# A change to a kernel

A Trainium2 kernel in raw Bass. Each change is traced through the code before it is run; then its result is given, and at the end why.

## The inputs

From the reference program:

~~~python
D_MODEL = 1024
BATCH = 1
SEQ = 512
DEPTH = 1
CHUNK = 64
CONV_CH = D_MODEL
CONV_WIDTH = 31
SG_WIDTH = D_MODEL
SG_HEADS = 8
SG_HEAD_DIM = SG_WIDTH // SG_HEADS
SG_BLOCK = 128
N_GROUPS = 4
EXPERTS_PER_GROUP = 8
N_EXPERTS = N_GROUPS * EXPERTS_PER_GROUP
TOP_K = 2
D_EXPERT = D_MODEL // 2
EXPERT_BLOCK = 256
IN_COLS = 2 * CONV_CH + 2 * SG_WIDTH + 2 * D_MODEL
EPS = 1e-6
N_HEADS_A = 8
HEAD_DIM_A = 64
N_IDX_HEADS = 16
IDX_DIM = 64
TOPK_MAX = 256
N_HEADS_B = 8
QK_NOPE_DIM = 64
QK_ROPE_DIM = 32
V_DIM_B = 64
Q_LORA = 384
KV_LORA = 256
D_MIX = N_HEADS_A * HEAD_DIM_A + N_HEADS_B * V_DIM_B
D_FF = 2816
ROPE_THETA = 10000.0
Q_BLOCK = 128
PROJ_SIZES = (
    N_HEADS_A * HEAD_DIM_A,
    HEAD_DIM_A,
    HEAD_DIM_A,
    N_IDX_HEADS * IDX_DIM,
    IDX_DIM,
    N_IDX_HEADS,
    Q_LORA,
    KV_LORA,
    QK_ROPE_DIM,
)
D_PROJ = sum(PROJ_SIZES)
_drawn_inputs = setup_inputs
def setup_inputs(seed=0):
    out = dict(first_inputs(seed))
    for name, value in second_inputs(seed + 1).items():
        if name != "x":
            out[name + "_2"] = value
    return out
def setup_inputs(seed=0):
    import zlib
    import numpy as np
    out = dict(_drawn_inputs(seed))
    spreads = {}
    factors = {'conv_ln_g': 2.897,
     'sg_ln_g': 3.708,
     'sg_ln_b': 3.307,
     'b_sg': 4.55,
     'b_router_group': 3.818,
     'b_router_expert': 4.312,
     'g_q_lat_2': 5.801,
     'g_kv_lat_2': 3.269,
     'g_ffn2_2': 3.158}
    for name, (base, spread) in spreads.items():
        noise = np.random.default_rng([zlib.crc32(name.encode()), seed]).standard_normal(out[name].shape)
        drawn = base * np.exp(spread * noise) if base else spread * noise
        out[name] = __import__('jax').numpy.asarray(drawn.astype(out[name].dtype))
    for name, factor in factors.items():
        out[name] = (out[name] * factor).astype(out[name].dtype)
    return out
~~~

## The kernel

This version passes the check below. Parts that the changes do not touch are left out, as marked.

~~~python
from contextlib import ExitStack
import numpy as np
import concourse.bass as bass
from concourse import mybir
P = 128
T = 512
TT = T // P
D = 1024
KT = D // P
EPS = 1e-6
CONV_W = 31
PAD = CONV_W - 1
# ... lines 13 to 21 left out
PASSES = (TOP * T) // CAP + EXPERTS
# ... lines 23 to 30 left out
HA, HDA, HI, HB = 8, 64, 16, 8
NOPE, ROPE, VB = 64, 32, 64
# ... lines 33 to 59 left out
K_ID, K_ONE, K_UP, K_RA, K_RB = 0, 128, 256, 384, 512
K_CB = 640
# ... lines 62 to 65 left out
K_SA, K_CBT, K_SB = K_CA + T, K_CA + 2 * T, K_CA + 3 * T
# ... lines 67 to 70 left out
def constants():
# ... lines 72 to 91 left out
        return np.arange(T, dtype=np.float32)[None, :] * inv.astype(np.float32)[:, None]
# ... lines 93 to 95 left out
    rope = ((p >= NOPE) & (p < NOPE + ROPE))[:, None]
# ... lines 97 to 102 left out
def program(nc, A, out):
    with ExitStack() as ctx:
        def sb(name, n, dt=F32):
            return ctx.enter_context(nc.sbuf_tensor(name, [P, n], dt))
        def sem(name):
            return ctx.enter_context(nc.semaphore(name))
# ... lines 109 to 131 left out
        eps_col = eps_t[:, 0:1]
        sq_ = sb("sq", 2 * T)
        junk = sb("unused_squares", T)
# ... lines 135 to 140 left out
        ident, ones = const[:, K_ID:K_ID + P], const[:, K_ONE:K_ONE + P]
# ... lines 142 to 164 left out
        AR = 25600
        with ExitStack() as c1:
            hhi_ = c1.enter_context(nc.sbuf_tensor("h_hi", [P, KT * T], F32R))
            hlo_ = c1.enter_context(nc.sbuf_tensor("h_lo", [P, KT * T], F32R))
            with nc.sbuf_tensor("arena1", [P, AR + 112], F32) as ar1:
                pass
            row_weight, small = ar1[:, AR:AR + PASSES + 4], ar1[:, AR + PASSES + 4:AR + 112]
# ... lines 172 to 184 left out
            with nc.sbuf_tensor("arena3", [P, AR], F32) as ar3:
                pass
        with nc.sbuf_tensor("expert_input", [P, 2 * KT * T], F32) as hx_:
# ... lines 188 to 227 left out
        psum = ctx.enter_context(nc.psum_tensor("psum", [P, 8, T], F32))
# ... lines 229 to 271 left out
        sq_r = sem("square_ready")
        sq_u = sem("square_summed")
        diag_r = sem("row_scales_on_diagonal")
        bc_r = sem("row_scales_summed")
        gain_r = sem("gains_ready")
        std_r = sem("root_ready")
# ... lines 278 to 286 left out
        def dlink(eng, ins):
            chain["d"] += 1
            ins.then_inc(dchain, 1)
            eng.wait_ge(dchain, chain["d"])
        cnt = dict.fromkeys(("sq_act", "sq_pe", "inverse"), 0)
        cnt["rsq"], cnt["rroot"], cnt["mean"] = 5 * TT, TT + 3, 3
        def square(eng, src, gain=1.0):
            if cnt["sq_act"] >= 2:
                eng.wait_ge(sq_u, cnt["sq_act"] - 1)
            eng.activation(sq[:, cnt["sq_act"] % 2, :], src, ACT.Square, scale=gain).then_inc(sq_r, 1)
            cnt["sq_act"] += 1
        def squares(eng, src, tile_wait, n=KT, gain=None):
# ... lines 299 to 301 left out
        def sum_squares(eng, b, n=KT):
            for k in range(n):
                eng.wait_ge(sq_r, cnt["sq_pe"] + 1)
                eng.matmul(psum[:, b, :], ones, sq[:, cnt["sq_pe"] % 2, :], start=(k == 0),
                           stop=(k == n - 1)).then_inc(sq_u, 1)
                cnt["sq_pe"] += 1
        def root(eng, b, width=D):
            eng.wait_ge(sq_u, cnt["sq_act"])
            eng.activation(stat_std[:, :], psum[:, b, :], ACT.Sqrt, bias=eps_col, scale=1.0 / width).then_inc(std_r, 1)
        def inverse(eng):
            cnt["inverse"] += 1
            eng.wait_ge(std_r, cnt["inverse"])
# ... lines 314 to 319 left out
        def turn_half(eng, bt, half, ready=None):
# ... lines 321 to 327 left out
        def turned_high(eng, n, bt, gain, ks):
            for k in ks:
                eng.wait_ge(rows_t, n * KT + k + 1)
                eng.activation(hhi[:, k, :], psum[:, bt + k % 4, :], ACT.Identity, scale=gain[:, k:k + 1]).then_inc(hi_r, 1)
        def turned_low(eng, n, bt, gain, ks):
            for k in ks:
# ... lines 334 to 340 left out
        def square_half(eng, stage, half, ts):
            for t in ts:
                rows_ready(eng, stage, half, t)
                square_row(eng, junk[:, :], rows_tok[:, t, half * HALF:half * HALF + HALF],
                           stat(R_B if half else R_A, t))
        def mean_of_first(eng, squares_):
            eng.wait_ge(rsq_r, squares_)
            eng.tensor_scalar(stat(R_SUM), stat(R_A), 1.0 / D, EPS, ALU.mult, ALU.add).then_inc(mean_r, 1)
        def root_of_halves(eng, means):
            eng.wait_ge(mean_r, means)
            eng.wait_ge(rsq_r, cnt["rsq"])
            for t in range(TT):
                eng.activation(stat(X_SQ, t), stat(R_B, t), ACT.Sqrt, bias=stat(R_SUM, t), scale=1.0 / D).then_inc(rroot_r, 1)
        def on_diagonal(eng, scales, n):
            eng.tensor_tensor(diag.rearrange("p (t q) -> p t q", q=P), ident.unsqueeze(1).to_broadcast([P, TT, P]),
                              scales.unsqueeze(2).to_broadcast([P, TT, P]), ALU.mult).then_inc(diag_r, 1)
        def invert_roots(eng, roots_, n):
# ... lines 358 to 368 stand in the diff
            bt = 4 * ((g + 1) % 2)
            group_read(eng, g - 2)
            for k in range(4):
# ... lines 372 to 378 left out
        def load_chunk(eng, c, slot, src, second=None, n2=0):
# ... lines 380 to 386 left out
        def split_hi(eng, c0, k, i=0, step=0, up=None, n=CN):
# ... lines 388 to 394 left out
        def split_lo(eng, c0, k, i=0, step=0, n=CN):
# ... lines 396 to 403 left out
        def mul_chunk(eng, c0, k, g, kts, xh, xl, first, last, i=0, step=0, ms=range(4)):
# ... lines 405 to 412 left out
        def mul_group(eng, c0, g, xh, xl, i=0, step=0):
# ... lines 414 to 436 left out
        V_SUM, V_MEAN, V_SQ, V_INV, V_OFF = 8, 12, 16, 20, 24
        R_A, R_SUM, R_B = 28, 32, 36
        C_SUM, C_MEAN, C_SQ, C_INV, C_OFF = 40, 44, 48, 52, 56
        def stat(o, t=None):
            return small[:, o:o + TT] if t is None else small[:, o + t:o + t + 1]
# ... lines 442 to 447 left out
        def sp_vectors(sp):
# ... lines 449 to 453 left out
            sp.dma_start(tap_rows[0:CONV_W, :], A["conv_w"][0]).then_inc(vec_in, 16)
        def sp_block1(sp):
            sp.dma_start(const[:, 0:K_UP], A["consts"][:, 0:K_UP]).then_inc(consts_in, 16)
            for t in range(TT):
                sp.dma_start(x_tok[:, t, :], A["x"][0, t * P:(t + 1) * P, :]).then_inc(x_in[t], 16)
# ... lines 459 to 470 left out
            sp.dma_start(wsg_in, A["w_sg"].rearrange("o h q k -> q (o h) k")).then_inc(sg_in, 16)
# ... lines 472 to 474 left out
            sp.dma_start(const[:, K_UP:K_N], A["consts"][:, K_UP:K_N]).then_inc(tables_in, 16)
# ... lines 476 to 478 left out
            with nc.allow_non_contiguous_dma(reason="gains in the order of the gathered rows"):
                for h in range(2):
                    sp.dma_start(row_gain[:, :].rearrange("p (c h) -> p h c", h=2)[:, h, :],
                                 A["norm_ffn_g"].rearrange("o (h p c) -> (o h) p c", h=2, c=4)[h]).then_inc(tables_in, 16)
# ... lines 483 to 486 left out
            for c in range(18, 48):
                load_in(c)
                if c in (20, 24, 28, 32):
                    r = c - 20
                    sp.wait_ge(pad_r, 3)
                    sp.dma_start(y_dram.rearrange("(p r) d -> p r d", p=P)[:, r:r + 4, :],
                                 junk[:, :].unsqueeze(1).to_broadcast([P, 4, HALF])).then_inc(moe["prepared"], 16)
# ... lines 494 to 502 left out
        def pool_block1(pool):
# ... lines 504 to 506 left out
            pool.memset(junk[:, :], 0.0).then_inc(pad_r, 1)
# ... lines 508 to 526 left out
        def pe_block1(pe):
            pe.wait_ge(consts_in, 16)
            pe.wait_ge(mixg_in, 16)
            pe.transpose(psum[:, 7, 0:KT], mix_rows[0:KT, :], ident[0:KT, 0:KT]).then_inc(vec_t, 1)
# ... lines 531 to 663 left out
        def act_block1(act):
            def read_group(g):
# ... lines 666 to 677 left out
                for m in range(4):
                    ins = act.activation(goal[g][:, 4 * (g % 2) + m, :], bank(g, m), kinds[g],
                                         bias=col("b_in", order[g] // P + m))
                ins.then_inc(evac[g % 2], 1)
            def first_taps(g):
                group_read(act, g)
                act.wait_ge(pad_r, 1)
                for c in (2 * g, 2 * g + 1):
                    act.activation(conv[:, c, :], a_pad[:, c, 0:T], ACT.Identity, bias=col("conv_b", c),
                                   scale=conv_w[:, c, 0:1]).then_inc(conv_0, 1)
            def read_rows(dst, i, sum_):
# ... lines 689 to 691 left out
                act.activation(dst[:, t, :], psum[:, b:b + 2, :].rearrange("p b n -> p (b n)"), ACT.Identity,
                               accum_out=stat(sum_, t)).then_inc(rows_r, 1)
            def square_rows(src, i, mean, sum_):
# ... lines 695 to 697 left out
                act.activation(row_squares, src[:, t, :], ACT.Square, bias=stat(mean, t), accum_out=stat(sum_, t)).then_inc(
                    rsq_r, 1)
            def root_rows(n, sum_, dst):
                act.wait_ge(rsq_r, TT + n * TT)
                act.activation(stat(dst), stat(sum_), ACT.Sqrt, bias=eps_col, scale=1.0 / D).then_inc(rroot_r, 1)
            def norm_rows(rows, i, scale, off):
                t = i % TT
                act.wait_ge(rinv_r, TT + i // TT + 1)
                act.activation(rows[:, t, :], rows[:, t, :], ACT.Identity, bias=stat(off, t), scale=stat(scale, t)).then_inc(
# ... lines 707 to 715 left out
            def conv_act(k):
                act.wait_ge(rows_t, 2 * KT + k + 1)
                act.activation(conv[:, k, :], psum[:, k, :], ACT.Silu, bias=col("conv_ln_b", k),
                               scale=col("conv_ln_g", k)).then_inc(c_r, 1)
# ... lines 720 to 722 left out
            act.dma_start(mix_rows[0:KT, :], A["norm_mix_g"].rearrange("o (k p) -> (o k) p", p=P)).then_inc(mixg_in, 16)
            act.wait_ge(eps_r, 1)
            for t in range(TT):
                act.wait_ge(rsq_r, t + 1)
                act.activation(stat(X_INV, t), stat(X_SQ, t), ACT.Sqrt, bias=eps_col, scale=1.0 / D).then_inc(rroot_r, 1)
                act.wait_ge(rinv_r, t + 1)
                act.activation(xn_tok[:, t, :], x_tok[:, t, :], ACT.Identity, scale=stat(X_INV, t)).then_inc(rn_r, 1)
            split_hi(act, C_IN, 0, up=0)
            act.wait_ge(vec_r, 1)
            for k in range(KT):
                act.wait_ge(rows_t, k + 1)
                act.activation(hhi[:, k, :], psum[:, k, :], ACT.Identity, scale=mix_gain[:, k:k + 1]).then_inc(hi_r, 1)
# ... lines 735 to 788 left out
            for t in range(TT):
# ... lines 790 to 793 left out
                act.activation(junk[:, :], x1_tok[:, t, 0:HALF], ACT.Square, accum_out=stat(R_A, t)).then_inc(rsq_r, 1)
        def dve_block1(dve):
            dve.wait_ge(vec_t, 1)
            dve.tensor_copy(mix_gain[:, :], psum[:, 7, 0:KT]).then_inc(vec_r, 1)
            def x_square(t):
                dve.wait_ge(x_in[t], 16)
                dve.tensor_tensor_reduce(out=x_squares[:, t, :], in0=x_tok[:, t, :], in1=x_tok[:, t, :], op0=ALU.mult,
                                         op1=ALU.add, scale=1.0, scalar=0.0, accum_out=stat(X_SQ, t)).then_inc(rsq_r, 1)
            def x_inverse(t):
                dve.wait_ge(rroot_r, t + 1)
                dve.reciprocal(stat(X_INV, t), stat(X_INV, t)).then_inc(rinv_r, 1)
# ... lines 805 to 816 left out
            def read_glu(g):
                dve.wait_ge(w_used, C_IN + 4 * g + 4)
                dve.wait_ge(sig_r, g + 1)
                for m in range(2):
                    k = 2 * g + m
                    ins = dve.scalar_tensor_tensor(out=a_pad[:, k, PAD:APW], in0=bank(g, 2 + m), scalar=col("b_in", k),
# ... lines 823 to 838 left out
            def mean_rows(n, sum_, dst):
                dve.wait_ge(rows_r, n * TT)
                dve.tensor_scalar(stat(dst), stat(sum_), -1.0 / D, None, ALU.mult).then_inc(mean_r, 1)
            def invert_rows(n, inv, mean, off):
                dve.wait_ge(rroot_r, TT + n)
                dlink(dve, dve.reciprocal(stat(inv), stat(inv)))
                dve.tensor_tensor(stat(off), stat(mean), stat(inv), ALU.mult).then_inc(rinv_r, 1)
# ... lines 846 to 866 left out
            def read_gated(g, name, gate_):
                dve.wait_ge(w_used, 4 * g + 4)
                for m in range(4):
                    k = 4 * (g % 2) + m
                    ins = dve.scalar_tensor_tensor(out=gate_[:, k, :], in0=bank(g, m), scalar=col(name, k),
# ... lines 872 to 942 left out
        def residual_rows(dve, stage, half, used, scale=None, ts=range(TT)):
            g = ROWS_G[stage] + half
            for t in ts:
# ... lines 946 to 950 left out
                if scale is None:
                    ins = dve.tensor_tensor(rows, bank(g, t), rows, ALU.add)
                else:
                    ins = dve.scalar_tensor_tensor(out=rows, in0=bank(g, t), scalar=scale, in1=rows, op0=ALU.mult,
# ... lines 955 to 1027 left out
        def sp_moe(sp):
# ... lines 1029 to 1058 left out
            sp.dma_start(sq_[:, :], A["norm_final_g"].rearrange("(o d) -> o d", o=1).to_broadcast([P, D])).then_inc(tables_in, 16)
# ... lines 1060 to 1195 left out
        def act_moe(act):
            for t in range(TT):
                x1_ready(act, 1, t)
                act.wait_ge(rsq_r, 4 * TT + t)
                act.activation(junk[:, :], x1_tok[:, t, HALF:D], ACT.Square, accum_out=stat(R_B, t)).then_inc(rsq_r, 1)
# ... lines 1201 to 1205 left out
            act.activation(stat(R_SUM), stat(R_SUM), ACT.Sqrt, bias=eps_col, scale=1.0 / D).then_inc(rroot_r, 1)
            act.wait_ge(moe["scale"], 1)
            for t in range(TT):
                act.activation(h_tok[:, t, :], x1_tok[:, t, :], ACT.Identity, scale=token_scale[:, t, :]).then_inc(
                    moe["h_tok"], 1)
            act.wait_ge(moe["exp_in"], 2)
            act.activation(ex, ex, ACT.Exp).then_inc(moe["exp"], 1)
# ... lines 1213 to 1228 left out
        def dve_moe(dve):
# ... lines 1230 to 1244 left out
            dve.tensor_tensor(stat(R_SUM), stat(R_A), stat(R_B), ALU.add).then_inc(mean_r, 1)
            dve.wait_ge(rroot_r, TT + 3)
            dve.reciprocal(token_scale.rearrange("p t o -> p (t o)"), stat(R_SUM)).then_inc(moe["scale"], 1)
# ... lines 1248 to 1261 left out
            dve.wait_ge(moe["scale"], 1)
# ... lines 1263 to 1280 left out
            dve.wait_ge(moe["exp"], 1)
# ... lines 1282 to 1312 left out
            for j in range(TOP):
                ins = dve.tensor_tensor(
# ... lines 1315 to 1459 left out
        def sp_ffn(sp, j):
# ... lines 1461 to 1482 left out
            if j:
                sp.dma_start(sq_[:, :], A["g_final_2"].rearrange("(o d) -> o d", o=1).to_broadcast([P, D])).then_inc(
# ... lines 1485 to 1506 left out
        def act_ffn(act, j):
# ... lines 1508 to 1516 left out
            if j == 0:
# ... lines 1518 to 1525 left out
                act.activation(stat(X_INV), stat(X_SQ), ACT.Sqrt, bias=eps_col, scale=1.0 / D).then_inc(rroot_r, 1)
# ... lines 1527 to 1534 left out
                act.activation(stat(V_INV), stat(V_SQ), ACT.Sqrt, bias=eps_col, scale=1.0 / D).then_inc(rroot_r, 1)
# ... lines 1536 to 1641 left out
            if j == 0:
                split_lo(dve, C_MIX, 0, n=NARROW)
                residual_rows(dve, 1, 1, C_DN[0] + 2 * N_UP, 0.5)
        mx = {n: sem("mix_" + n) for n in (
# ... lines 1646 to 1652 stand in the diff
        KK, KV, CKV, CQ = 1, 2, 3, 5
        kz = tiles(ar3[:, 6144:8192])
        w_uq = ar3[:, 8192:10496].rearrange("p (k n) -> p k n", k=3)
        w_uk = ar3[:, 10496:11520].rearrange("p (k n) -> p k n", k=2)
# ... lines 1657 to 1660 left out
        qB = qi
        sc_at = {1: 22784, 2: 23040, 3: 23424}
        sc = {b: ar3[:, o:o + P * (b + 1)] for b, o in sc_at.items()}
        pr = tiles(ar3[:, 23936:25472])
        p_buf = [pr[:, 0, :], pr[:, 1, :], pr[:, 2, :], mixb[:, KK, :]] + [mixb[:, CQ + k, :] for k in range(3)]
        pT_buf = [sq[:, 0, :], sq[:, 1, :], mixb[:, CKV, :], mixb[:, CKV + 1, :]]
        NP, NT = len(p_buf), len(pT_buf)
        neg_max, p_sum, p_inv = (stat_mean[:, o:o + NP] for o in (32, 48, 64))
# ... lines 1669 to 1671 left out
        ropes = [(mixb[:, KK, :], "A"), (mixb[:, KV, :], "B")]
        ropes += [(qi[:, k, :], "A") for k in range(8)] + [(qa[:, k, :], "A") for k in range(4)]
        R_KV, R_QI, R_QA = 2, 2, 10
        rot_of = {"A": const[:, K_RA:K_RA + P], "B": const[:, K_RB:K_RB + P]}
        cos_of = {"A": const[:, K_CA:K_CA + T], "B": const[:, K_CBT:K_CBT + T]}
        sin_of = {"A": const[:, K_SA:K_SA + T], "B": const[:, K_SB:K_SB + T]}
        HQ = NOPE + ROPE
        after_groups = hx_
        q_rope = after_groups[:, 0:1024].rearrange("p (r n) -> p r n", n=T)
# ... lines 1681 to 1686 stand in the diff
        rot_bank = [4, 5] + [0, 1, 2, 3] + [4, 5, 6, 7] + [4, 5, 6, 7]
# ... lines 1688 to 1694 stand in the diff
            return ar3[:, o:o + 2 * P * (b + 1)].rearrange("p (j n) -> p j n", j=2)
        idx_pairs = [(q, b) for q in range(HI // 2) for b in (3, 2, 1)]
        phase_of = [0] * 4 + [4] * 4
        idx_after = {9: (0, 1), 10: (2, 3), 13: (4, 5), 14: (6, 7)}
        N_IDX = len(idx_pairs)
        units = [("B", 2 * q + j, b) for q in range(HB // 2) for b in range(TT) for j in range(2)]
        units += [("A", h, b) for b in range(TT) for h in range(HA)]
        NB = HB * TT
        MO_K = (2, 3, 0, 1)
        part_done = [8 * q + 8 for q in range(4)] + [NB + 8 * TT - 6 + 2 * q for q in range(4)]
        part_at = {8 * q + 16: q for q in range(4)}
        part_at.update({NB + 8 * TT + 2 * q: 4 + q for q in range(3)})
        olo_k = each(olo, 4) + [hlo[:, 4 + k, :] for k in range(4)]
# ... lines 1708 to 1714 stand in the diff
                slot = (C_MIX + k) % RAW
                sp.dma_start(raw[:, slot, :, dst:dst + n], wv[:, 2 * (k % 4):2 * (k % 4) + 2, src:src + n]).then_inc(s, 16)
            with nc.allow_non_contiguous_dma(reason="narrow columns"):
                for k in range(4):
                    sp.wait_ge(w_lo, C_MIX + k - RAW + 1)
                    cols(k, 0, C_KA, 64, w_raw[(C_MIX + k) % RAW])
                    for dst, src, n in ((64, C_KI, 64), (128, C_VA, 64), (192, C_KR, ROPE), (224, C_WI, 2 * HI),
# ... lines 1722 to 1731 left out
            wuq = A["w_uq_2"].rearrange("o (k p) (h f) -> (o k) p h f", p=P, f=HQ)
            for k in range(3):
                sp.dma_start(w_uq[:, k, 0:HB * NOPE].rearrange("p (h f) -> p h f", f=NOPE),
                             wuq[k][:, :, 0:NOPE]).then_inc(mx["w_uq_in"], 16)
                sp.dma_start(w_uq[:, k, HB * NOPE:HB * HQ].rearrange("p (h f) -> p h f", f=ROPE),
                             wuq[k][:, :, NOPE:HQ]).then_inc(mx["w_uq_in"], 16)
            wkv = A["w_ukv_2"].rearrange("o (k p) (h f) -> (o k) p h f", p=P, f=P)
            for k in range(2):
                for part, o in ((w_uk, 0), (w_uv, NOPE)):
                    sp.dma_start(part[:, k, :].rearrange("p (h f) -> p h f", f=NOPE),
# ... lines 1742 to 1744 left out
            wo = A["w_out_2"].rearrange("o (k p) n -> p (o k) n", p=P)
            for g in range(2):
                for k in range(4):
                    load_chunk(sp, C_MO + 4 * g + k, (C_MO + k) % RAW,
                               wo[:, 2 * MO_K[k]:2 * MO_K[k] + 2, CN * g:CN * g + CN])
                    if g == 1 and k == 1:
# ... lines 1751 to 1756 stand in the diff
            if u == 0:
                pe.wait_ge(mx["v_in"], TT)
# ... lines 1759 to 1765 stand in the diff
                pe.wait_ge(at_["max"], u - 1)
            if kind == "B":
                lhs, rhs = qB[0:HQ, h, b * P:b * P + P], kB[0:HQ, h, 0:S]
            else:
                rows = slice(HDA * (h % 2), HDA * (h % 2) + HDA)
# ... lines 1771 to 1779 stand in the diff
            pe.wait_ge(s, n)
            if u >= 2:
                pe.wait_ge(at_["p_t_in"], u - 1)
            for t in range(b + 1):
                mm = pe.transpose(psum[:, 2 + u % 2, t * P:t * P + P], p_buf[u % NP][:, t * P:t * P + P], ident)
            mm.then_inc(at_["p_t"], 1)
        def weigh(pe, u):
            kind, h, b = units[u]
            if kind == "A" and b == 0:
# ... lines 1789 to 1791 left out
            pe.wait_ge(at_["p_t_in"], u + 2)
# ... lines 1793 to 1798 left out
            mm.then_inc(at_["out"], 2)
        def pe_mix(pe):
            first_group(pe, C_MIX, G_MIX, 5, lambda: group_read(pe, G_DN[0] + 1), 2, range(3))
            def rotate_rows(rs):
                group_read(pe, G_MIX + rot_group[rs[0]])
                for r in rs:
                    src, kind = ropes[r]
                    pe.matmul(psum[:, rot_bank[r], :], rot_of[kind], src, start=True, stop=True).then_inc(mx["rot"], 1)
            def turn_kv():
                pe.wait_ge(mx["rope"], R_KV)
                for t in range(TT):
                    mm = pe.transpose(psum[:, 7, t * P:t * P + P], mixb[:, KV, t * P:t * P + P], ident)
                mm.then_inc(mx["kv_t"], 1)
            def index_pair(p):
                q, b = idx_pairs[p]
                S = P * (b + 1)
                if b == 3:
                    pe.wait_ge(mx["rope"], R_QI + q + 1)
                    pe.wait_ge(mx["rot_read"], R_QI + (4 if q < 4 else 8))
                if p >= 2:
                    pe.wait_ge(mx["relu"], p - 1)
                for j in range(2):
                    rows = slice(64 * j, 64 * j + 64)
# ... lines 1822 to 1832 stand in the diff
                    pe.wait_ge(evac[g % 2], seen(g) - 1)
                if c == 8:
                    pe.wait_ge(mx["rot_read"], R_KV)
# ... lines 1836 to 1848 left out
                    rotate_rows(range(6, 10))
                for q in idx_after.get(c, ()):
                    for p in range(3 * q, 3 * q + 3):
# ... lines 1852 to 1857 stand in the diff
                for k in range(2):
                    mm = pe.matmul(psum[:, q, :], w_uk[:, k, q * P:q * P + P], mixb[:, CKV + k, :], start=(k == 0), stop=(k == 1))
                mm.then_inc(mx["nope"], 1)
            rotate_rows(range(R_QA, len(ropes)))
# ... lines 1862 to 1868 left out
            pe.wait_ge(mx["rot_read"], len(ropes))
# ... lines 1870 to 1875 left out
            for q in range(HB // 2):
# ... lines 1877 to 1880 left out
                if q < 2:
                    pe.wait_ge(mx["q_raw"], q + 1)
                    pe.wait_ge(mx["q_in"], 32)
                    pe.matmul(psum[:, 6 + q, :], q_turn, q_rope[:, q, :], start=True, stop=True).then_inc(mx["q_rot"], 1)
# ... lines 1885 to 1904 left out
        def act_mix(act):
# ... lines 1906 to 1918 left out
            def rows_of_kv():
# ... lines 1920 to 1922 left out
                act.activation(wi_tok, kv_ps[:, :, HQ:HQ + HI], ACT.Copy, scale=float(HI * 64) ** -0.5).then_inc(
# ... lines 1924 to 1931 left out
            def square_latents():
                group_read(act, G_MIX + 3)
                act.wait_ge(mx["rope"], R_QA)
                for k in range(5):
                    act.activation(lat_sq[k], mixb[:, (CQ + k) if k < 3 else (CKV + k - 3), :], ACT.Square).then_inc(sq_r, 1)
            def root_latents():
# ... lines 1938 to 1944 stand in the diff
                else:
                    split_hi(act, C_MO, c - 18)
                if c == 6:
# ... lines 1948 to 1956 left out
            for h in range(HB):
                act.wait_ge(mx["nope"], h // 2 + 1)
                half = slice(h % 2 * NOPE, h % 2 * NOPE + NOPE)
# ... lines 1960 to 1963 left out
            for r in range(2):
                act.wait_ge(mx["q"], r + 1)
                act.activation(q_rope[:, r, :], psum[:, 4 + r, :], ACT.Copy).then_inc(mx["q_raw"], 1)
            for h in range(HB):
                act.wait_ge(mx["nope"], (HB + h) // 2 + 1)
                half = slice(h % 2 * NOPE, h % 2 * NOPE + NOPE)
                act.activation(qB[0:NOPE, h, :], psum[half, h // 2, :], ACT.Copy).then_inc(mx["nope_in"], 1)
            def exp(u):
                b = units[u][2]
                act.wait_ge(at_["max"], u + 1)
# ... lines 1974 to 1983 stand in the diff
                if u >= NT:
                    act.wait_ge(at_["out"], u - NT + 1)
                act.activation(pT_buf[u % NT][:, 0:P * (b + 1)], psum[:, 2 + u % 2, 0:P * (b + 1)], ACT.Copy).then_inc(
                    at_["p_t_in"], 1)
            def high(n):
                act.wait_ge(at_["out"], part_done[n])
                act.activation(ohi[:, out_tile(n), :], psum[:, 4 + n % 4, :], ACT.Copy).then_inc(mx["hi"], 1)
            for u in range(len(units) + 5):
                if u >= 5:
# ... lines 1993 to 2000 stand in the diff
            for k in range(SPLIT, 8):
                split_hi(act, C_MO, k)
                if k == 5:
# ... lines 2004 to 2006 left out
        def dve_mix(dve):
            dsts = [ar3[:, 2560:4096], ar3[:, 18688:20736], ar3[:, 20736:22784], ar3[:, 4096:6144], ar3[:, 0:2048]]
            def read_group(g):
                dve.wait_ge(w_used, C_MIX + 4 * g + 4)
                b, n = 4 * ((G_MIX + g) % 2), 4 if g else NARROW // P
                dve.tensor_tensor(tiles(dsts[g]), psum[:, b:b + n, :],
                                  stat_std[:, :].unsqueeze(1).to_broadcast([P, n, T]), ALU.mult).then_inc(
# ... lines 2014 to 2022 left out
            def sine(r):
                kind = ropes[r][1]
                dve.wait_ge(mx["rot"], r + 1)
                if r >= 3:
                    dve.wait_ge(mx["rope"], r - 2)
                dve.tensor_tensor(pr[:, r % 3, :], psum[:, rot_bank[r], :], sin_of[kind], ALU.mult).then_inc(
                    mx["rot_read"], 1)
            def rotated(r):
                src = ropes[r][0]
                dve.wait_ge(mx["rot_read"], r + 1)
                dve.wait_ge(mx["cos"], r + 1)
                if r:
                    dve.tensor_tensor(src, cos_at(r), pr[:, r % 3, :], ALU.add).then_inc(mx["rope"], 1)
                    return
                for i in range(4):
# ... lines 2038 to 2043 stand in the diff
                        sine(r)
                    if r > rs[0]:
                        rotated(r - 1)
            def accumulate(q):
                if q == 0:
                    dve.wait_ge(mx["kv_tok"], 2)
                for j in range(2):
                    for i, b in enumerate((3, 2, 1)):
                        dve.wait_ge(mx["relu"], 3 * q + i + 1)
                        part, w = relu_of(q, b)[:, j, :], wi_tok[:, b, 2 * q + j:2 * q + j + 1]
                        if q == 0 and j == 0:
                            dve.tensor_scalar(sc[b], part, w, None, ALU.mult).then_inc(mx["acc"], 1)
                        else:
                            dve.wait_ge(mx["acc"], 6 * q + 3 * j + i - 2)
                            dve.scalar_tensor_tensor(out=sc[b], in0=part, scalar=w, in1=sc[b], op0=ALU.mult,
                                                     op1=ALU.add).then_inc(mx["acc"], 1)
            triangle = const[:, K_CB + 384:K_CB + 512]
            def mask_corners():
                dve.wait_ge(mx["acc"], 2 * N_IDX)
                for b in (1, 2, 3):
                    dlink(dve, dve.tensor_tensor(sc[b][:, b * P:b * P + P], sc[b][:, b * P:b * P + P], triangle, ALU.add))
            def choose(i):
# ... lines 2066 to 2073 left out
                if r == ROUNDS - 1:
                    dve.wait_ge(mx["marked"], 3 * r + b)
                    dlink(dve, dve.tensor_scalar(sc[b], sc[b], MARK, NEG, ALU.not_equal, ALU.mult))
            done = 0
            def choose_to(n):
                nonlocal done
# ... lines 2080 to 2093 stand in the diff
                        split_lo(dve, C_MIX, c + 2)
                    else:
                        split_lo(dve, C_MO, c - 18)
                if c % 4 == 3:
                    read_group(c // 4)
                if c == 4:
                    rope(range(0, 2))
                if c == 8:
                    rope(range(2, 6))
                if c == 12:
                    rope(range(6, 10))
# ... lines 2105 to 2116 stand in the diff
                dve.tensor_tensor(q_pr[:, r, :], psum[:, 6 + r, :], q_sin, ALU.mult).then_inc(mx["q_rot_read"], 1)
# ... lines 2118 to 2127 stand in the diff
                if kind == "B":
                    bias, scale = const[:, K_CB + 384 - P * b:K_CB + 512], float(HQ) ** -0.5
# ... lines 2130 to 2135 stand in the diff
                                         op1=ALU.min, scale=-scale, scalar=-FAR,
                                         accum_out=neg_max[:, u % NP:u % NP + 1]).then_inc(at_["max"], 1)
            def low(n):
                dve.wait_ge(mx["hi"], n + 1)
                dve.tensor_tensor(olo_k[out_tile(n)], psum[:, 4 + n % 4, :], ohi[:, out_tile(n), :].bitcast(F32),
                                  ALU.subtract).then_inc(mx["lo"], 1)
            def invert(u):
                dve.wait_ge(at_["exp"], u + 1)
                dve.reciprocal(p_inv[:, u % NP:u % NP + 1], p_sum[:, u % NP:u % NP + 1]).then_inc(at_["inverse"], 1)
            def divide(u):
                dve.wait_ge(at_["inverse"], u + 1)
                part = p_buf[u % NP][:, 0:P * (units[u][2] + 1)]
                dve.tensor_scalar(part, part, p_inv[:, u % NP:u % NP + 1], None, ALU.mult).then_inc(at_["p_dve"], 1)
            late = 6 * ROUNDS - BEHIND - 6
            for u in range(len(units) + 3):
                if u < len(units):
                    softmax_in(u)
                if 2 <= u < len(units) + 2:
                    invert(u - 2)
                if u % 2 == 0 and u >= NB + 4:
                    divide(u - 3)
                choose_to(BEHIND + 6 + late * min(u + 1, NB) // NB)
# ... lines 2158 to 2170 left out
        def pool_mix(pool):
            pool.wait_ge(tables_in, 48)
            pool.wait_ge(w_used, C_MIX)
            for r in range(R_QA):
                group_read(pool, G_MIX + rot_group[r])
                if r >= 3:
                    pool.wait_ge(mx["rope"], r - 2)
                pool.tensor_tensor(cos_at(r), ropes[r][0], cos_of[ropes[r][1]], ALU.mult).then_inc(mx["cos"], 1)
            pool.wait_ge(mx["acc"], 2 * N_IDX)
            for h in range(HB):
                pool.tensor_copy(kB[pe_rows, h, :], mixb[pe_rows, KV, :]).then_inc(mx["k_pe"], 1)
            pool.wait_ge(mx["k_pe"], HB)
            for r in range(R_QA, len(ropes)):
# ... lines 2184 to 2194 stand in the diff
                pool.tensor_scalar(p_u, p_u, p_inv[:, u % NP:u % NP + 1], None, ALU.mult).then_inc(at_["p_pool"], 1)
        o_in = sem("out_rows_ready")
        stored = sem("out_stored")
        out_tok = ar3[:, 0:4096].rearrange("p (t d) -> p t d", d=D)
# ... lines 2199 to 2206 left out
        def act_last(act):
            act_ffn(act, 1)
            act.wait_ge(mean_r, 6)
            act.activation(stat(V_OFF), stat(R_SUM), ACT.Sqrt)
            for t in range(TT):
                square_half(act, 3, 1, (t,))
                act.wait_ge(rsq_r, cnt["rsq"])
                act.activation(stat(X_SQ, t), stat(R_B, t), ACT.Sqrt, bias=stat(R_SUM, t), scale=1.0 / D).then_inc(rroot_r, 1)
        def dve_last(dve):
# ... lines 2216 to 2218 left out
            def normed(t):
                dve.wait_ge(rroot_r, ROOTS + t + 1)
                dlink(dve, dve.reciprocal(stat(X_INV, t), stat(X_SQ, t)))
# ... lines 2222 to 2284 left out
~~~

## The check

Each version is built for the chip and then run in the instruction-level simulator with its race detector on. The run must end, and the outputs must be finite and agree with the reference within bounds. A version can fail by a data race, a semaphore race, a deadlock, NaN or inf, wrong values, a read of memory that it has not written, or a refusal by the build. The simulator fills memory that was never written with NaN and refuses most reads of bytes that still belong to an earlier tile. The race detector takes semaphore waits and drains, with what follows from them, as order. Queue order serves between TensorE's matmuls and transposes, except in the row-tile case below; on another engine it does not order a compute instruction's write after an earlier compute instruction's read, whatever the distance. It also counts as data races, when nothing orders them, two engines on one PSUM bank and 32-partition quadrant, reads included; two matmuls from different row tiles of one tiling mode into one bank and quadrant; and two Pool instructions in which different Q7 cores both read or both write the same 16 partitions, the cores being counted from each operand's start partition. A wait on an engine's compute instruction covers its earlier compute instructions. Most reads of SBUF or PSUM bytes last written under another tensor's name are refused, padding included.

## Change 1, to the kernel above

~~~diff
--- before.py
+++ after.py
@@ -358,11 +358,12 @@
             eng.wait_ge(rroot_r, roots_)
             dlink(eng, eng.reciprocal(stat(X_INV), stat(X_SQ)))
             on_diagonal(eng, stat(X_INV), n)
+        SPREAD_AT, LATENTS_AT = {1: 1, 2: 2, 3: 5}, 3
         def spread(eng, n, bt):
-            eng.wait_ge(diag_r, n)
+            eng.wait_ge(diag_r, SPREAD_AT[n])
             eng.matmul(psum[:, bt, :], ones, diag, start=True, stop=True).then_inc(bc_r, 1)
         def spread_read(eng, n, bt):
-            eng.wait_ge(bc_r, n)
+            eng.wait_ge(bc_r, SPREAD_AT[n])
             eng.tensor_copy(stat_std[:, :], psum[:, bt, :]).then_inc(evac[(bt // 4) % 2], 1)
             eng.wait_ge(evac[(bt // 4) % 2], seen(TURNED[n - 1]) - 1)
         def first_group(eng, c0, g, n, ready, spread_at, ms=range(4)):
@@ -1646,7 +1647,8 @@
             "w_uq_in", "w_ukv_in", "rot", "rot_read", "cos", "rope", "kv_t", "kv_tok", "idx", "relu", "acc",
             "lat", "q", "q_raw", "q_rot", "q_rot_read", "q_cos", "q_rope", "q_in", "nope", "nope_in", "k_pe", "v", "v_in",
             "best", "marked", "hi", "lo")}
-        at_ = {n: sem("att_" + n) for n in ("score", "max", "exp", "inverse", "p_pool", "p_act", "p_dve", "p_t", "p_t_in", "out")}
+        q_rope_in = [(mx["q_in"], 96), (sem("mix_q_rope_in"), 64)]
+        at_ = {n: sem("att_" + n) for n in ("score", "max", "exp", "inverse", "p_pool", "p_dve", "p_t", "p_t_in", "out")}
         kv_cols = [sem(f"mix_columns_in{k}") for k in range(4)]
         qa = tiles(ar3[:, 0:2048])
         mixb = tiles(ar3[:, 2048:6144])
@@ -1681,6 +1683,7 @@
         q_cos, q_sin = after_groups[:, 1024:1536], after_groups[:, 1536:2048]
         q_turn = after_groups[:, 2048:2048 + P]
         q_pr = after_groups[:, 2560:3584].rearrange("p (r n) -> p r n", n=T)
+        sine_of_query = [after_groups[:, 3584 + T * i:4096 + T * i] for i in range(4)]
         def cos_at(r):
             return cosb[:, r % 3, :] if r < R_QA else ropes[r][0]
         pe_rows = slice(NOPE, HQ)
@@ -1688,7 +1691,9 @@
         rot_group = [0] * 2 + [1] * 4 + [2] * 4 + [4] * 4
         cosb = tiles(ar3[:, 17152:18688])
         lat_sq = [sq[:, 0, :], sq[:, 1, :]] + [cosb[:, k, :] for k in range(3)]
-        lat_root = [junk[:, :], pr[:, 0, :]]
+        lat_diag = [junk[:, :], pr[:, 0, :]]
+        lat_of = [(0, 0), (0, 1), (0, 2), (1, 3), (1, 4)]
+        LAT = V_SUM
         relu_at = {3: 0, 2: 1024, 1: 1792}
         def relu_of(q, b):
             o = 12544 + 2304 * (q % 2) + relu_at[b]
@@ -1708,7 +1713,7 @@
         def out_tile(n):
             return 4 + n if n < 4 else n - 4
         ROUNDS = TOPK // 8
-        AMONG, STEPS, BEHIND = (15, 16, 17, 18, 19), 6, 42
+        AMONG, STEPS, AHEAD, BEHIND = (15, 16, 17, 18, 19), 6, 38, 70
         def sp_mix(sp):
             wv = A["w_in_2"].rearrange("o (k p) n -> p (o k) n", p=P)
             def cols(k, dst, src, n, s):
@@ -1751,6 +1756,11 @@
                         sp.wait_ge(w_used, C_MIX + 20)
                         sp.dma_start(q_turn, A["consts"][:, K_Q:K_Q + P]).then_inc(mx["q_in"], 16)
                         sp.dma_start(after_groups[:, 1024:2048], A["consts"][:, K_Q + P:K_I2]).then_inc(mx["q_in"], 16)
+                        for r in range(2):
+                            sp.wait_ge(mx["q_rope"], r + 1)
+                            for h in range(4 * r, 4 * r + 4):
+                                j = slice(ROPE * (h % 4), ROPE * (h % 4) + ROPE)
+                                sp.dma_start(qB[pe_rows, h, :], q_rope[j, r, :]).then_inc(q_rope_in[r][0], 16)
         def scores(pe, u):
             kind, h, b = units[u]
             S = P * (b + 1)
@@ -1759,7 +1769,7 @@
                 pe.wait_ge(mx["nope_in"], 2 * HB)
                 pe.wait_ge(mx["k_pe"], HB)
             if kind == "B" and b == 0:
-                pe.wait_ge(mx["q_rope"], h + 1)
+                pe.wait_ge(*q_rope_in[h // 4])
             if u == NB:
                 pe.wait_ge(mx["rope"], len(ropes))
             if u >= 2:
@@ -1771,9 +1781,11 @@
                 lhs, rhs = qa[rows, h // 2, b * P:b * P + P], kz[rows, h % 2, 0:S]
             pe.matmul(psum[:, u % 2, 0:S], lhs, rhs, start=True, stop=True).then_inc(at_["score"], 1)
         def p_done(u):
+            if u < NB:
+                return at_["p_pool"], u + 1
             if u % 2 == 0:
-                return at_["p_pool"], u // 2 + 1
-            return (at_["p_act"], u // 2 + 1) if u < NB else (at_["p_dve"], (u - NB) // 2 + 1)
+                return at_["p_pool"], NB + (u - NB) // 2 + 1
+            return at_["p_dve"], (u - NB) // 2 + 1
         def turn_p(pe, u):
             b = units[u][2]
             s, n = p_done(u)
@@ -1822,11 +1834,17 @@
                     pe.matmul(psum[:, phase_of[q] + 2 * (p % 2) + j, 0:S], qi[rows, q, b * P:b * P + P],
                               kz[rows, 2 + j, 0:S], start=True, stop=True).then_inc(mx["idx"], 1)
             def sum_latents():
-                for k in range(5):
-                    pe.wait_ge(sq_r, k + 1)
-                    mm = pe.matmul(psum[:, k // 3, :], ones, lat_sq[k], start=(k in (0, 3)), stop=(k in (2, 4)))
-                    if k in (2, 4):
-                        mm.then_inc(sq_u, 1)
+                for n, ks in enumerate(((0, 1, 2), (3, 4))):
+                    pe.wait_ge(sq_r, ks[-1] + 1)
+                    for t in range(TT):
+                        for k in ks:
+                            mm = pe.matmul(psum[:, n, t:t + 1], lat_sq[k][:, t * P:t * P + P],
+                                           ones[:, 0:1], start=(k == ks[0]), stop=(k == ks[-1]))
+                    mm.then_inc(sq_u, 1)
+            def spread_latents():
+                for n in range(2):
+                    pe.wait_ge(diag_r, LATENTS_AT + n)
+                    pe.matmul(psum[:, 1 + n, :], ones, lat_diag[n], start=True, stop=True).then_inc(bc_r, 1)
             for c in range(4, 4 * N_MIX):
                 g, k = G_MIX + c // 4, c % 4
                 if k == 0:
@@ -1852,6 +1870,8 @@
                         index_pair(p)
                 if c == 17:
                     sum_latents()
+                if c == 18:
+                    spread_latents()
             pe.wait_ge(mx["w_ukv_in"], 64)
             pe.wait_ge(mx["lat"], 5)
             for q in range(HB // 2):
@@ -1938,7 +1958,8 @@
                 act.wait_ge(rsq_r, cnt["rsq"])
                 for n, width in enumerate((QL, KVL)):
                     act.wait_ge(sq_u, n + 1)
-                    act.activation(lat_root[n], psum[:, n, :], ACT.Sqrt, bias=eps_col, scale=1.0 / width).then_inc(std_r, 1)
+                    act.activation(stat(LAT + TT * n), psum[:, n, 0:TT], ACT.Sqrt, bias=eps_col,
+                                   scale=1.0 / width).then_inc(std_r, 1)
             for c in range(4, 20):
                 if c + 2 < 20:
                     mix_hi(c + 2)
@@ -1974,10 +1995,6 @@
                 act.activation(p_buf[u % NP][:, 0:P * (b + 1)], p_buf[u % NP][:, 0:P * (b + 1)], ACT.Exp,
                                bias=neg_max[:, u % NP:u % NP + 1], scale=-1.0, accum_out=p_sum[:, u % NP:u % NP + 1]).then_inc(
                     at_["exp"], 1)
-            def divide(u):
-                act.wait_ge(at_["inverse"], u + 1)
-                part = p_buf[u % NP][:, 0:P * (units[u][2] + 1)]
-                act.activation(part, part, ACT.Identity, scale=p_inv[:, u % NP:u % NP + 1]).then_inc(at_["p_act"], 1)
             def p_t(u):
                 b = units[u][2]
                 act.wait_ge(at_["p_t"], u + 1)
@@ -1993,8 +2010,6 @@
                     p_t(u - 5)
                 if 1 <= u < len(units) + 1:
                     exp(u - 1)
-                if u % 2 == 0 and 4 <= u < NB + 4:
-                    divide(u - 3)
                 if u in part_at:
                     high(part_at[u])
             high(7)
@@ -2038,6 +2053,11 @@
                     a, b = slice(64 * (i // 2), 64 * (i // 2) + 64), slice(64 * (i % 2), 64 * (i % 2) + 64)
                     ins = dve.tensor_tensor(kz[b, i, :], cos_at(r)[a], pr[a, r % 3, :], ALU.add)
                 ins.then_inc(mx["rope"], 1)
+            def sines_of_queries():
+                for r in range(R_QA, len(ropes)):
+                    dve.wait_ge(mx["rot"], r + 1)
+                    dve.tensor_tensor(sine_of_query[r - R_QA], psum[:, rot_bank[r], :], sin_of["A"], ALU.mult).then_inc(
+                        mx["rot_read"], 1)
             def rope(rs):
                 for r in range(rs[0], rs[-1] + 2):
                     if r <= rs[-1]:
@@ -2080,14 +2100,20 @@
                 while done < n:
                     choose(done)
                     done += 1
+            def invert_latents():
+                dve.wait_ge(std_r, 2)
+                dlink(dve, dve.reciprocal(small[:, LAT:LAT + 2 * TT], small[:, LAT:LAT + 2 * TT]))
+                for n in range(2):
+                    dve.tensor_tensor(lat_diag[n].rearrange("p (t q) -> p t q", q=P),
+                                      ident.unsqueeze(1).to_broadcast([P, TT, P]),
+                                      stat(LAT + TT * n).unsqueeze(2).to_broadcast([P, TT, P]), ALU.mult).then_inc(diag_r, 1)
             def latents():
                 group_read(dve, G_MIX + 3)
                 for n, (name, first, k_n) in enumerate((("g_q_lat_2", CQ, 3), ("g_kv_lat_2", CKV, 2))):
-                    dve.wait_ge(std_r, n + 1)
-                    dlink(dve, dve.reciprocal(lat_root[n], lat_root[n]))
+                    dve.wait_ge(bc_r, LATENTS_AT + n)
                     for k in range(k_n):
                         dve.scalar_tensor_tensor(out=mixb[:, first + k, :], in0=mixb[:, first + k, :], scalar=col(name, k),
-                                                 in1=lat_root[n], op0=ALU.mult, op1=ALU.mult).then_inc(mx["lat"], 1)
+                                                 in1=psum[:, 1 + n, :], op0=ALU.mult, op1=ALU.mult).then_inc(mx["lat"], 1)
             for c in range(3, 20):
                 if c >= 4:
                     if c + 2 < 20:
@@ -2105,12 +2131,15 @@
                 for q in idx_after.get(c, ()):
                     accumulate(q)
                 if c == 17:
+                    invert_latents()
+                if c == 19:
                     latents()
                 if c in AMONG:
                     if c == AMONG[0]:
                         mask_corners()
                     choose_to(STEPS * (c - AMONG[0] + 1))
-            rope(range(R_QA, len(ropes)))
+            choose_to(AHEAD)
+            sines_of_queries()
             choose_to(BEHIND)
             for r in range(2):
                 dve.wait_ge(mx["q_rot"], r + 1)
@@ -2118,10 +2147,7 @@
                 choose_to(BEHIND + 3 * r + 3)
                 dve.wait_ge(mx["q_rot_read"], r + 1)
                 dve.wait_ge(mx["q_cos"], r + 1)
-                for h in range(4 * r, 4 * r + 4):
-                    j = slice(ROPE * (h % 4), ROPE * (h % 4) + ROPE)
-                    dve.tensor_tensor(qB[pe_rows, h, :], q_rope[j, r, :], q_pr[j, r, :], ALU.add).then_inc(mx["q_rope"], 1)
-            dve.wait_ge(mx["rope"], len(ropes))
+                dve.tensor_tensor(q_rope[:, r, :], q_rope[:, r, :], q_pr[:, r, :], ALU.add).then_inc(mx["q_rope"], 1)
             def softmax_in(u):
                 kind, h, b = units[u]
                 S = P * (b + 1)
@@ -2130,6 +2156,8 @@
                 else:
                     bias, scale = triangle if b == 0 else sc[b], float(HDA) ** -0.5
                 dve.wait_ge(at_["score"], u + 1)
+                if u == NB:
+                    dve.wait_ge(mx["rope"], len(ropes))
                 if u >= NP:
                     dve.wait_ge(at_["p_t"], u - NP + 1)
                 dve.tensor_tensor_reduce(out=p_buf[u % NP][:, 0:S], in0=psum[:, u % 2, 0:S], in1=bias, op0=ALU.add,
@@ -2184,11 +2212,14 @@
                 pool.wait_ge(mx["rot"], r + 1)
                 pool.tensor_tensor(cos_at(r), ropes[r][0], cos_of[ropes[r][1]], ALU.mult).then_inc(mx["cos"], 1)
             pool.wait_ge(mx["cos"], len(ropes))
+            for r in range(R_QA, len(ropes)):
+                pool.wait_ge(mx["rot_read"], r + 1)
+                pool.tensor_tensor(cos_at(r), cos_at(r), sine_of_query[r - R_QA], ALU.add).then_inc(mx["rope"], 1)
             pool.wait_ge(mx["q_in"], 32)
             for r in range(2):
                 pool.wait_ge(mx["q_rot"], r + 1)
                 pool.tensor_tensor(q_rope[:, r, :], q_rope[:, r, :], q_cos, ALU.mult).then_inc(mx["q_cos"], 1)
-            for u in range(0, len(units), 2):
+            for u in [*range(NB), *range(NB, len(units), 2)]:
                 b = units[u][2]
                 pool.wait_ge(at_["inverse"], u + 1)
                 p_u = p_buf[u % NP][:, 0:P * (b + 1)]
~~~

### Trace

1. Hunks in order.
- `spread`/`spread_read` wait on `SPREAD_AT[n]` = 1, 2, 5; `LATENTS_AT` = 3 (`diag_r`, `bc_r`).
- `p_act` is dropped. `q_rope_in` pairs `(q_in, 96)` with a new semaphore and 64.
- `sine_of_query` is four tiles at `after_groups` 3584 to 5632.
- `lat_diag` = `junk`, `pr[:,0]`; `LAT` = 8 in `small`. `lat_of` is unread in the printed lines.
- `AHEAD` = 38, `BEHIND` = 70.
- SP gains eight DMAs from `q_rope` into `qB`, and the PE wait changes to match.
- `p_done` gives all B units to Pool.
- `sum_latents` makes [128,1] outputs in banks 0 and 1; `spread_latents` uses banks 1 and 2.
- ACT roots go to `stat(8)` and `stat(12)`; ACT `divide` is removed.
- DVE gains `sines_of_queries` and `invert_latents`; `latents` moves to c=19 and reads PSUM. The `qB` adds become an in-place `q_rope` add. The rope wait moves to u=NB.
- Pool gains four adds incrementing `rope`, and more divisions.

2. Counts of `diag_r` and `bc_r`. Spreads 1 and 2 give 1 and 2. `invert_latents` gives `diag_r` 3 and 4, and PE waits `LATENTS_AT + n` = 3, 4. `bc_r` becomes 3 and 4, and DVE waits for exactly those. The third spread is then 5 on both. Most of the body of `first_group` is left out.

3. `sum_latents`, n=0. The t=0 group runs k=0 (start), 1, 2 (stop) into column 0; t=1 then starts in column 1. The Trainium skill (PSUM page) says `first_mm` clears bits over the bank, not data. Each group is closed before the next start, so columns 0 to 3 keep their sums. lhsT is [128,128] and rhs [128,1], so the output is the channel sum of token t*128+m on partition m, the layout `stat` uses. `sq_r` waits are 3 and 5, matching five squares. Operands are F32 tensors. Values are right.

4. Banks. Can PE overwrite bank 1 while ACT reads it? ACT reads `psum[:, 1, 0:TT]` for n=1 and increments `std_r` to 2; DVE waits `std_r` 2 before `diag_r` 3, and PE waits for that. Bank 2 last held group 3; `group_read(act, G_MIX + 3)` precedes the squares on which PE waited. DVE reads bank 1 while PE may write bank 2, which are different banks. The nope matmuls on banks 0 to 3 follow `pe.wait_ge(mx["lat"], 5)`. No collision.

5. `lat_diag[1]` = `pr[:,0,:]`. DVE's `rotated(9)` read it, and DVE queue order does not order this write. ACT's `act.wait_ge(mx["rope"], R_QA)` precedes its squares, then `std_r` 2, which DVE awaits: ordered. `junk`: earlier square writers are covered by `act.wait_ge(rsq_r, cnt["rsq"])` ahead of the roots. PE's reads of both are covered by DVE's `bc_r` 4 wait before `softmax_in(0)` rewrites `p_buf[0]`. The reciprocal is linked by `dlink` before both products read it. `stat(8)` and `stat(12)` hold old block-1 sums and negated means; the columns are written by ACT before DVE reads them.

6. Deadlock near c=17 to 19. DVE at c=17 has already split chunk 19, then waits for roots. PE sums after chunk 17, and its spread at c=18 needs DVE's c=17 only. `read_group(4)` at c=19 needs `w_used` C_MIX+20, which comes after PE's spread. `latents` follows, then PE's `lat` wait. No cycle.

7. `sine_of_query`. `hx_` shares bytes with `h_hi` (words 0 to 4096) and `h_lo` (4096 to 8192); the sines cover `hhi[7]` and `hlo[0..2]`. DVE's `read_group(4)` waited for chunk 19's matmuls, the last readers. Width 5632 is below 8192. Could attention outputs overwrite the sines early? The printed output tiles there, `hlo[4..7]`, start at 6144. If `ohi` lies on `h_hi`, its tile 7 is written after `part_done[3]` = 32 outputs, long after Pool's adds, which precede `q_cos`, hence `q_rope`, hence the scores. The `ohi`, `kB` and `v` declarations are left out. Nothing printed conflicts.

8. Pool adds. The inputs `cos_at(r)` = `qa` were written by Pool; `pool.wait_ge(mx["cos"], len(ropes))` stands before, which the GPSIMD page requires only across cores but serves here too. The sine is awaited by `rot_read` r+1 (11 to 14). Both operands are in SBUF, so Pool is legal. PE read `qa` for the rotation before `rot` r+1, which Pool awaited.

9. `rope` is incremented by DVE (1 to 10) and by Pool (11 to 14). Can they mix? Pool's first add waits `rot_read` 11, a DVE increment issued after rope 10, and that wait covers earlier DVE instructions. Waits up to 10 therefore see DVE only. PE waits 14 at u=NB before reading `qa`.

10. Removed DVE wait before attention. It covered `pr` reads by `rotated`; step 5 gives that order through `std_r`. `p_buf[3..6]` are `mixb` tiles; PE's reads precede `score` 1, ACT's reads precede `std_r`, and Pool's read of KK was awaited through `cos`.

11. `q_rope` path. The DVE add waits `q_rot_read` r+1 and `q_cos` r+1, covering both inputs. SP waits `q_rope` r+1, then sends h = 4r..4r+3 from partitions 32*(h%4) to 64..95. Old readers of `qi`: PE index matmuls are covered by DVE's `relu` waits, Pool by `cos`. ACT writes `qB[0:NOPE]`, other partitions. `q_in`: 32 + 4*16 = 96; the second: 4*16 = 64. Each PE wait is for a full total, so the warning about DMAs sharing a semaphore does not bite. The 32 wait: could r=0 copies fill it? They are issued only after `q_rope` 1, which needs PE's q_rot, itself after 32. PE's repeated wait for 32 is already met.

12. SP now waits `q_rope` before loading C_MO chunks 6 and 7. Who needs them before that? Printed early splits reach `C_MO` 0 and 1, and the `range(SPLIT, 8)` loop follows attention. DVE's path to `q_rope` needs `q_rot`, `q_cos` and `choose_to`, none behind those chunks. PE's `w_ukv_in` loads are issued earlier. No cycle is visible.

13. Sines on DVE wait `rot` 11..14; PE emits these after nope matmuls, needing `lat` 5. PE's later `rot_read` 14 wait is met before banks 4..7 are reused. Pool's adds do not block DVE's sines.

14. `p_done`: u=0 gives Pool 1; u=31 gives 32; u=32 gives 33; u=33 gives DVE 1; u=63 gives DVE 16. The Pool list is 0..31 then 32, 34..62, 48 increments; u=62 needs 32+15+1 = 48. DVE `divide` starts at loop u=36 with unit 33 and ends at 66 with 63. `p_inv` slot reuse: `invert(u+7)` follows `softmax_in(u+9)`, whose `p_t` wait reaches unit u+2, after Pool's division of u. Slot 7-deep waits need units already inverted, so no deadlock.

15. `choose_to`: 30, 38, 70, 73, 76, then up to 76+late = 6*ROUNDS. All rounds end by u=NB-1, before A units read `sc`.

16. `latents` reads one PSUM operand, `psum[:, 1 + n, :]`, with SBUF `in0`: legal.

17. Weighing. No fault follows from the printed lines. The riskiest new access is DVE writing `pr[:,0,:]` as `lat_diag[1]` after its own reads; ACT's `rope` R_QA wait, followed by DVE's `std_r` 2 wait, closes it. Residual risk lies in left-out placements overlapping the sine tiles. The forecast is a pass.

Verdict before the run: it passes the check (chance of passing: 82 in 100).

### Result

The version passed the check. It also gave the right result on a Trainium2 chip.

## Why change 1 passed

A near version failed with a data race:

~~~text
PsumBankConflict: PSUM bank conflict (core 0): Activation READ(psum) and the earlier PE WRITE(psum) both use PSUM bank 0, partitions 0-31, and nothing orders them: the earlier instruction is PE instruction #5222 and engine Activation is only synchronized with PE instructions through #5214.
Prior Instruction I-6091 :  PE Matmult out=[dt.float32@psum_set+7:[[4096, 128], [1, 1]]] in=[dt.float32@const_set+128:[[3272, 128], [1, 1]], dt.float32@arena3_set+18560:[[25600, 128], [1, 128]]] start_tensor_calc=False stop_tensor_calc=True tile_size=(128, 128) tile_position=(0, 0)  update:S[square_summed]++1
[cut]
~~~

From that version to this one:

~~~diff
--- before.py
+++ after.py
@@ -1757,9 +1757,9 @@
                         sp.dma_start(q_turn, A["consts"][:, K_Q:K_Q + P]).then_inc(mx["q_in"], 16)
                         sp.dma_start(after_groups[:, 1024:2048], A["consts"][:, K_Q + P:K_I2]).then_inc(mx["q_in"], 16)
-            for r in range(2):
-                sp.wait_ge(mx["q_rope"], r + 1)
-                for h in range(4 * r, 4 * r + 4):
-                    j = slice(ROPE * (h % 4), ROPE * (h % 4) + ROPE)
-                    sp.dma_start(qB[pe_rows, h, :], q_rope[j, r, :]).then_inc(q_rope_in[r][0], 16)
+                        for r in range(2):
+                            sp.wait_ge(mx["q_rope"], r + 1)
+                            for h in range(4 * r, 4 * r + 4):
+                                j = slice(ROPE * (h % 4), ROPE * (h % 4) + ROPE)
+                                sp.dma_start(qB[pe_rows, h, :], q_rope[j, r, :]).then_inc(q_rope_in[r][0], 16)
         def scores(pe, u):
             kind, h, b = units[u]
@@ -1839,5 +1839,5 @@
                     for t in range(TT):
                         for k in ks:
-                            mm = pe.matmul(psum[:, 0, TT * n + t:TT * n + t + 1], lat_sq[k][:, t * P:t * P + P],
+                            mm = pe.matmul(psum[:, n, t:t + 1], lat_sq[k][:, t * P:t * P + P],
                                            ones[:, 0:1], start=(k == ks[0]), stop=(k == ks[-1]))
                     mm.then_inc(sq_u, 1)
@@ -1959,5 +1959,5 @@
                 for n, width in enumerate((QL, KVL)):
                     act.wait_ge(sq_u, n + 1)
-                    act.activation(stat(LAT + TT * n), psum[:, 0, TT * n:TT * n + TT], ACT.Sqrt, bias=eps_col,
+                    act.activation(stat(LAT + TT * n), psum[:, n, 0:TT], ACT.Sqrt, bias=eps_col,
                                    scale=1.0 / width).then_inc(std_r, 1)
             for c in range(4, 20):
~~~

The easiest place to break is the new latent sum. `mm.then_inc(sq_u, 1)` fires after the first group, so ACT can pass `act.wait_ge(sq_u, n + 1)` with n=0 and read while PE is still issuing the n=1 matmuls. The passing line `psum[:, n, t:t + 1]` puts the second group in bank 1, so ACT's read of `psum[:, 0, 0:TT]` shares no bank with it. ACT reads bank 1 only after `sq_u` 2, and PE rewrites it only after `diag_r` 3, which follows `std_r` 2.

The near version wrote `psum[:, 0, TT * n + t:TT * n + t + 1]`. The message's PE write at `psum_set+7` is n=1, t=3. Its input `arena3_set+18560` is `lat_sq[4]` (18176) plus 384. The n=1 group has 8 matmuls, so #5214 is the last of n=0 and #5222 the last of n=1. The ACT instruction is not printed; it is likely the n=0 Sqrt, reading columns 0 to 3. The rule, from the check and the message, goes by bank and 32-partition quadrant. The Trainium skill's PSUM page agrees: disjoint columns still collide on the chip. The near version was not run on a chip.

The trace in hindsight. The forecast was right, but the trace closes the deciding risk only in part. Step 4 orders ACT's read of bank 1 against the later spread. It never asks whether ACT's bank 0 read overlaps the n=1 sums, and step 17 names the `pr[:,0,:]` write as riskiest instead. Step 14 says "`invert(u+7)` follows `softmax_in(u+9)`"; that unit exists only for u up to 54. For u=55 and 56, `softmax_in(63)`, which waits `p_t` 57, gives the cover. Step 7 rests on left-out placement of `ohi` and `kB`, and on `hx_` sharing bytes with `h_hi`; step 12 rests partly on left-out splits. The pass shows no conflict reported there.

To carry over. When a reader is released after the first of several short PSUM groups, check that the groups still being written lie in another bank or quadrant, not merely in other columns.
